# A change to a kernel

A Trainium2 kernel in raw Bass. Each change is traced through the code before it is run; then its result is given, and at the end why.

## The inputs

From the reference program:

~~~python
D_MODEL = 1024
BATCH = 1
SEQ = 512
DEPTH = 1
MLA_HEADS = 8
MLA_NOPE = 64
MLA_ROPE = 32
MLA_QK = MLA_NOPE + MLA_ROPE
MLA_V = 64
Q_LORA = 256
KV_LORA = 128
ROPE_THETA = 10000.0
Q_BLOCK = 128
RWKV_HEADS = 8
RWKV_HEAD = 64
RWKV_WIDTH = RWKV_HEADS * RWKV_HEAD
DECAY_LORA = 64
AAA_LORA = 64
GATE_LORA = 128
RWKV_SLAB = 3 * RWKV_WIDTH + DECAY_LORA + AAA_LORA + GATE_LORA
GN_EPS = 64e-5
IN_SIZES = (Q_LORA, KV_LORA, MLA_ROPE, RWKV_SLAB, D_MODEL, D_MODEL)
D_IN = sum(IN_SIZES)
N_EXPERTS = 32
TOP_K = 4
D_FF = D_MODEL
SWIGLU_LIMIT = 7.0
SWIGLU_ALPHA = 1.702
EXPERT_BLOCK = 128
NORM_EPS = 1e-6
kernel_name = 'hybrid_mla_rwkv7_moe_adaln'
~~~

The reference program's inputs, by name, type and shape:

~~~text
x: float32 [1, 512, 1024]
c: float32 [1, 1024]
positions: int32 [1, 512]
ada_w: float32 [1, 1024, 6144]
ada_b: float32 [1, 6144]
norm_mix_w: float32 [1, 1024]
norm_ffn_w: float32 [1, 1024]
w_in: float32 [1, 1024, 4256]
q_a_norm_w: float32 [1, 256]
w_q_up: float32 [1, 256, 768]
kv_a_norm_w: float32 [1, 128]
w_kv_up: float32 [1, 128, 1024]
q_norm_w: float32 [1, 96]
k_norm_w: float32 [1, 96]
w_o_mla: float32 [1, 512, 1024]
rwkv_mu: float32 [1, 1792]
rwkv_w0: float32 [1, 512]
rwkv_w2: float32 [1, 64, 512]
rwkv_a0: float32 [1, 512]
rwkv_a2: float32 [1, 64, 512]
rwkv_g2: float32 [1, 128, 512]
rwkv_k_k: float32 [1, 512]
rwkv_k_a: float32 [1, 512]
rwkv_r_k: float32 [1, 8, 64]
rwkv_ln_w: float32 [1, 512]
rwkv_ln_b: float32 [1, 512]
rwkv_w_o: float32 [1, 512, 1024]
w_out: float32 [1, 1024, 1024]
w_router: float32 [1, 1024, 32]
b_router: float32 [1, 32]
w_gate_up: float32 [1, 32, 1024, 2048]
b_gate_up: float32 [1, 32, 2048]
w_down: float32 [1, 32, 1024, 1024]
b_down: float32 [1, 32, 1024]
~~~

## The kernel

This version passes the check below. Parts that the changes do not touch are left out, as marked.

~~~python
import math
from contextlib import ExitStack
import concourse.bass as bass
from concourse import mybir
F32 = mybir.dt.float32
F32R = mybir.dt.float32r
BF16 = mybir.dt.bfloat16
I32 = mybir.dt.int32
U32 = mybir.dt.uint32
ALU = mybir.AluOpType
ACT = mybir.ActivationFunctionType
# ... lines 12 to 17 stand in the diff
HALF = ROPE // 2
Q_LORA, KV_LORA = 256, 128
WIDTH = 512
FT = WIDTH // P
MLA_IN = Q_LORA + KV_LORA + ROPE
SLAB = 3 * WIDTH + 256
GATES = MLA_IN + SLAB
NMU = SLAB // P
CH = 64
NCH = SEQ // CH
# ... lines 28 to 35 left out
RING = 3
# ... lines 37 to 46 left out
        self.sem, self.value, self.count = sem, {n: i + 1 for i, n in enumerate(names)}, 0
# ... lines 48 to 52 left out
    def at(self, name):
        return self.sem, self.value[name]
def names(fmt, n):
    return [fmt.format(i) for i in range(n)]
class Space:
    def __init__(self, nc, ctx, a):
        self.nc, self.ctx, self.a = nc, ctx, a
    def sb(self, ctx, **shapes):
        return [ctx.enter_context(self.nc.sbuf_tensor(f"sb_{name}", shape, dt)) for name, (shape, dt) in shapes.items()]
    def sem(self, ctx, name):
        return ctx.enter_context(self.nc.semaphore(name))
    def steps(self, ctx, name, order):
        return Steps(self.sem(ctx, name), order)
    def col(self, name, i=0):
        return self.cols[:, ROWS[name][0] + i:ROWS[name][0] + i + 1]
def ada_chunk(a, j, lo=0, hi=D):
    return a["ada_w"][0, lo:hi, 512 * j:512 * j + 512].rearrange("(k p) n -> p k n", p=P)
def ring_chunks(a):
# ... lines 71 to 73 left out
    chunks = [ada_chunk(a, ADA_ORDER[q]) for q in range(RING)]
# ... lines 75 to 80 left out
    return chunks
ADA0, LO, RKV, MLA, OA, OB, GA, GB, WOUT, N_CHUNKS = 0, 3, 4, 7, 8, 9, 10, 12, 14, 16
# ... lines 83 to 92 stand in the diff
ADA_ORDER = (0, 2, 1, 3)
# ... lines 94 to 107 stand in the diff
                      + [f"a{q}_{k}" for q in (0, 1) for k in accs] + ["mcol0", "gain0"] + [f"a2_{k}" for k in accs] + ["rstd"]
                      + [f"a3_{k}" for k in accs] + ["h0", "h2", "mcol1", "gain1", "h4", "h6"])
        act = g.steps(ctx, "a_act", ["sig", "mod0", "mod1", "sq0", "sq1", "sq2", "sq3", "std"] + names("xn{}", NT) + ["mod2", "mod3", "h1", "h3", "h5", "h7"])
        pe = g.steps(ctx, "a_pe", ["rows", "k0", "p0", "k1", "p1", "mcol0", "k2", "p2", "k3", "p3"] + names("h{}", HALF_K) + ["mcol1"] + names("h{}", KD)[HALF_K:])
        ps = g.ps
# ... lines 113 to 119 stand in the diff
            return chunk_loaded(g, q) if q < RING else (last_in, 16)
        @block.sync
        def _(sp):
            load_chunk(g, sp, 0)
            load_chunk(g, sp, 1)
            sp.wait_ge(*vec.at("rows"))
            for q in qs:
                j = ADA_ORDER[q]
                sp.dma_start(g.ada_b_rows[0:1, q, :], a["ada_b"][:, 512 * j:512 * j + 512]).then_inc(row_in[q], 16)
            sp.dma_start(g.x[:, :, :], a["x"][0].rearrange("(t p) d -> p t d", p=P)).then_inc(x_in, 16)
            load_chunk(g, sp, 2)
            sp.dma_start(g.ada_last[:, :, :], ada_chunk(a, ADA_ORDER[3])).then_inc(last_in, 16)
            for i in range(RING):
# ... lines 133 to 141 stand in the diff
            for name, (at, k) in ROWS.items():
                src = flat.get(name)
                if src is None:
                    src = a[name if name in a else "rwkv_" + name]
                sc.dma_start(g.stage[at:at + k, :], src.rearrange("a (k p) -> (a k) p", p=P)).then_inc(rows_in, 16)
            sc.wait_ge(*vec.at("cols"))
            sc.activation(g.sig[:, :], g.cols[:, 0:KD], ACT.Sigmoid).then_inc(*act("sig"))
            def small(dst, src):
# ... lines 150 to 159 left out
            def modulation(q):
                sc.wait_ge(*pe.at(f"p{q}"))
# ... lines 162 to 168 stand in the diff
            for t in range(NT):
                if t:
                    sc.wait_ge(*act.at(f"sq{t - 1}"))
                sc.activation(unused, g.x[:, t, :], ACT.Square, accum_out=g.ss[:, t:t + 1]).then_inc(*act(f"sq{t}"))
            sc.wait_ge(*act.at(f"sq{NT - 1}"))
            sc.wait_ge(g.eps_ready, 1)
# ... lines 175 to 181 stand in the diff
            feature(1)
            feature(3)
# ... lines 184 to 187 left out
        def _(ve):
# ... lines 189 to 195 left out
            ve.tensor_tensor(g.cond[:, :], g.cols[:, 0:KD], g.sig[:, :], ALU.mult).then_inc(*vec("cond"))
# ... lines 197 to 212 left out
            def gains(half):
                lo = HALF_K * half
                ve.wait_ge(*pe.at(f"mcol{half}"))
                ve.tensor_copy(g.mod1_cols[:, :].rearrange("p (s k) -> p s k", s=2)[:, :, lo:lo + HALF_K],
                               ps[0][:, 0:2 * KD].rearrange("p (s k) -> p s k", s=2)[:, :, lo:lo + HALF_K]).then_inc(*vec(f"mcol{half}"))
                ve.wait_ge(*vec.at(f"mcol{half}"))
                ve.scalar_tensor_tensor(g.gain[:, lo:lo + HALF_K], g.mod1_cols[:, KD + lo:KD + lo + HALF_K], 1.0, g.cols[:, at + lo:at + lo + HALF_K],
# ... lines 220 to 226 stand in the diff
            gains(0)
            accumulated(2)
            ve.wait_ge(*act.at("std"))
            ve.reciprocal(g.rstd[:, :], g.rstd[:, :]).then_inc(*vec("rstd"))
# ... lines 231 to 240 left out
        def _(te):
# ... lines 242 to 267 left out
            def features(k):
# ... lines 269 to 275 stand in the diff
            te.wait_ge(*vec.at("cols"))
# ... lines 277 to 289 left out
def make_constants(nc, g, pool, s):
# ... lines 291 to 304 left out
        for at in (slice(0, 64), slice(64, P)):
            step(pool.tensor_copy(dst[at, :], src[at, at]))
    whole = g.causal[:, :]
# ... lines 308 to 338 left out
    assert s.count <= N_CONSTS, s.count
# ... lines 340 to 346 stand in the diff
        flat = g.AR[:, :, :, :, :].rearrange("p i t x n -> p i (t x n)")
# ... lines 348 to 356 stand in the diff
        for name, n in (("front", 8), ("l0", 8), ("l1", 8), *((f"r{i}", 8) for i in f4), ("k0", 8)):
            late_at[name] = late_ops[done:done + n]
# ... lines 359 to 373 stand in the diff
        bank = {n: g.ps[j % 8] for j, n in enumerate(outs)}
        token = {"l0": (g.wa[:, :], 12), "l1": (g.sg[:, :], 13)}
# ... lines 376 to 378 left out
        def _(sp):
            def bias(j):
                sp.dma_start(bias_row[0:1, j % 2, :], g.a["ada_b"][:, 512 * (j + 4):512 * (j + 4) + 512]).then_inc(bias_in[j % 2], 16)
# ... lines 382 to 398 stand in the diff
                        sp.wait_ge(*pe.at(last))
# ... lines 400 to 405 stand in the diff
                j = outs.index(name)
                if j >= 8:
                    te.wait_ge(*(vec if outs[j - 8] in lerps else act).at(outs[j - 8]))
# ... lines 409 to 420 stand in the diff
                feature(f"k{i}", RKV + 1, i)
            te.wait_ge(*act.at("tanh"))
            for i in f4:
# ... lines 424 to 440 stand in the diff
        @block.scalar
        def _(sc):
            def own(name):
# ... lines 444 to 458 stand in the diff
                sc.activation(sw[:, i, :], bank[f"zw{i}"][:, :], ACT.Sigmoid, bias=g.col("w0", i)).then_inc(*act(f"zw{i}"))
                sc.wait_ge(*pe.at(f"za{i}"))
                sc.activation(al[:, i, :], bank[f"za{i}"][:, :], ACT.Sigmoid, bias=g.col("a0", i)).then_inc(*act(f"za{i}"))
            for i in f4:
# ... lines 463 to 473 stand in the diff
                sc.activation(ew[:, j, :], csum[:, j, :], ACT.Exp).then_inc(*act(f"ew{i}"))
                sc.wait_ge(*vec.at(f"Lp{i}"))
                sc.activation(sw[:, i, :], sw[:, i, :], ACT.Exp).then_inc(*act(f"ep{i}"))
                sc.activation(csum[:, j, :], csum[:, j, :], ACT.Exp, scale=-1.0).then_inc(*act(f"ei{i}"))
# ... lines 478 to 485 left out
            own("v3")
            exponentials(3)
# ... lines 488 to 498 stand in the diff
                    j, k = int(n[2]), int(n[3])
                    acc, before = late_acc[:, j % 2, :], bias_row[:, j % 2, :]
                    if k % 4 == 0:
                        h = 2 * j + k // 4
                        ve.wait_ge(late_in[h % 4], 16 * (h // 4 + 1))
# ... lines 504 to 522 left out
            for i in f4:
# ... lines 524 to 546 left out
                split = lambda x: x.rearrange("p (t n) -> p t n", t=NT)
# ... lines 548 to 561 left out
def phase_rwkv(nc, g):
    with ExitStack() as ctx:
# ... lines 564 to 625 left out
        vec = g.steps(ctx, "c_vec", vec_names)
        block = ctx.enter_context(nc.Block())
        ps = g.ps
# ... lines 629 to 645 left out
        def _(sp):
            sp.wait_ge(*pe.at("y"))
            sp.dma_start(g.w_q, g.a["w_q_up"][0].rearrange("(k p) n -> p k n", p=P)).then_inc(g.up_in, 16)
# ... lines 649 to 655 stand in the diff
                for u in range(UNITS):
# ... lines 657 to 686 left out
            for l in LEVELS:
# ... lines 688 to 691 left out
                for f in fts:
# ... lines 693 to 698 left out
                    for u in range(UNITS):
                        t, hh = unit(u)
# ... lines 701 to 854 left out
        def _(ve):
# ... lines 856 to 951 left out
                    ve.tensor_tensor(g.kr[:, :, :], g.kr[:, :, :], by_token(root_kv, ROPE), ALU.mult).then_inc(*vec("kr"))
# ... lines 953 to 960 left out
            def gated(f):
# ... lines 962 to 969 left out
            gated(3)
            ve.wait_ge(*pe.at(f"rs{NT - 1}"))
# ... lines 972 to 982 stand in the diff
        prob = g.qk[:, 0, :, :].rearrange("p h n -> p (h n)").rearrange("p (a n) -> p a n", n=SEQ)
# ... lines 984 to 995 left out
        vec = g.steps(ctx, "d_vec", ["ones"] + names("yn{}", FT)
                      + [x for t in ts for x in [f"{n}{t}" for n in ("red", "c1_", "s2_", "c2_", "s1_", "o1_", "o2_", "rk", "k0_", "k1_", "kr_")]
                         + ([f"tq{t - 1}0", f"tq{t - 1}1", f"fr{t - 1}", f"fs{t - 1}"] if t else []) + [f"rq{t}"]] + ["tq30", "tq31", "fr3", "fs3"]
                      + [x for u in units for x in ([f"ov{u - 3}"] if u >= 3 else []) + [f"mx{u}", f"ng{u}"] + ([f"rs{u - 1}"] if u else []) + ([f"md{late_after[u - 1]}"] if u - 1 in late_after else [])] + [f"rs{len(units) - 1}", f"ov{len(units) - 3}", f"ov{len(units) - 2}", f"ov{len(units) - 1}"])
        pool = g.steps(ctx, "d_pool", names("ya{}", FT) + ["g1", "g2"])
        outs = [f"{x}{t}" for t in ts for x in ("kv0_", "kv1_", "q0_", "q1_")]
# ... lines 1002 to 1010 left out
        block = ctx.enter_context(nc.Block())
        ps = g.ps
        last = len(units) - 1
        @block.sync
        def _(sp):
            for i, n in enumerate(("q_norm_w", "k_norm_w")):
                sp.dma_start(g.wcol[0:NOPE, i:i + 1], g.a[n][:, 0:NOPE].rearrange("a n -> n a"), allow_slow_non_contiguous=True).then_inc(cols_in, 16)
            load_chunk(g, sp, OA)
            sp.dma_start(ffn_row, g.a["norm_ffn_w"]).then_inc(ffn_in, 16)
            sp.wait_ge(*pe.at(f"q1_{NT - 1}"))
            load_chunk(g, sp, OB)
            sp.wait_ge(*pool.at("g2"))
            sp.dma_start(g.mod_rows, mod_row).then_inc(g.mod_out, 16)
            sp.wait_ge(g.mod_out, 16)
            load_chunk(g, sp, GA)
        @block.tensor
        def _(te):
# ... lines 1028 to 1075 left out
            def late_sum(j):
# ... lines 1077 to 1083 stand in the diff
            scores(0)
# ... lines 1085 to 1100 left out
        def _(po):
            for f in range(FT):
                po.wait_ge(*vec.at(f"yn{f}"))
                po.tensor_tensor(g.yT[:, f, :], g.Kt[:, f, :], g.bv[:, f, :], ALU.add).then_inc(*pool(f"ya{f}"))
            po.wait_ge(ffn_in, 16)
            po.wait_ge(*vec.at(f"md{LATE - 1}"))
            po.tensor_tensor(mod_row[:, 2, :], mod_row[:, 2, :], ffn_row, ALU.mult).then_inc(*pool("g1"))
            po.wait_ge(*pool.at("g1"))
            po.tensor_tensor(mod_row[:, 2, :], mod_row[:, 2, :], ffn_row, ALU.add).then_inc(*pool("g2"))
# ... lines 1110 to 1242 left out
            output(last)
# ... lines 1244 to 1251 stand in the diff
        tiles = [f"{x}{i}" for x in ("oa", "ob", "ga", "gb") for i in ks] + [f"w{t}{n}" for n in range(4) for t in ts]
# ... lines 1253 to 1271 stand in the diff
            sp.wait_ge(g.mod_out, 16)
            for i in range(2):
                sp.dma_start(g.mod_cols[:, i, :], g.mod_rows[0, 1 + i, :].rearrange("(k p) -> p k", p=P), allow_slow_non_contiguous=True).then_inc(cols_in, 16)
            sp.wait_ge(*vec.at("s7"))
            sp.dma_start(g.x[:, :, :], g.a["x"][0].rearrange("(t p) d -> p t d", p=P)).then_inc(rows_in, 16)
            sp.dma_start(g.mod[:, :, :], g.mod_rows.partition_broadcast(P).rearrange("p a r n -> p (a r) n")).then_inc(rows_in, 16)
        @block.tensor
        def _(te):
# ... lines 1280 to 1282 left out
            def product(name, pairs, cols=SEQ):
                j = tiles.index(name)
                if j >= 8:
                    te.wait_ge(*reader[tiles[j - 8]].at(tiles[j - 8]))
                for n, (lhsT, rhs) in enumerate(pairs):
                    mm = te.matmul(bank[name][:, 0:cols], lhsT, rhs, start=(n == 0), stop=(n == len(pairs) - 1))
                mm.then_inc(*pe(name))
            for x, o, src in (("a", OA, g.oT), ("b", OB, g.yT)):
# ... lines 1291 to 1296 stand in the diff
                    te.wait_ge(*vec.at(f"p{n}"))
                    at = slice(P * (i % 2), P * (i % 2) + P)
                    w_hi, w_lo = g.g_hi[:, n % 2, :, at], g.g_lo[:, n % 2, :, at]
# ... lines 1300 to 1304 left out
            for k in ks:
                w_hi, w_lo = g.g_hi[:, 0, k, :], g.g_lo[:, 0, k, :]
# ... lines 1307 to 1317 left out
            for n in range(1, 4):
                te.wait_ge(*vec.at(f"p{8 + n}"))
                w_hi, w_lo = g.g_hi[:, n % 2, :, :], g.g_lo[:, n % 2, :, :]
# ... lines 1321 to 1324 left out
        def piece_of(n):
            chunk, half = pieces[n]
# ... lines 1327 to 1332 stand in the diff
        def _(sc):
            def split_hi(n):
                sc.wait_ge(*chunk_loaded(g, pieces[n][0]))
                if n >= 2:
                    sc.wait_ge(*pe.at(through[n - 2]))
                sc.copy(g.g_hi[:, n % 2, :, :], piece_of(n)).then_inc(*act(f"p{n}"))
# ... lines 1339 to 1345 left out
            def branch(i):
                sc.wait_ge(*pe.at(f"oa{i}"))
                sc.copy(merged[:, i, :], bank[f"oa{i}"][:, :]).then_inc(*act(f"oa{i}"))
            def merged_hi(i):
                sc.wait_ge(*vec.at(f"m{i}"))
# ... lines 1351 to 1358 stand in the diff
            for i in range(4, 8):
# ... lines 1360 to 1388 left out
        def _(ve):
# ... lines 1390 to 1399 stand in the diff
            def gate(x, dst, i):
                ve.wait_ge(*act.at(f"{x}{i}"))
                ve.wait_ge(*(vec.at(f"ob{i}") if x == "gb" else act.at(f"oa{i}")))
                ve.tensor_tensor(dst[:, i, :], g.gated[:, i % 2, :], dst[:, i, :], ALU.mult).then_inc(*vec(f"{x}{i}"))
# ... lines 1404 to 1442 left out
        self.sem, self.place, self.n, self.done = sem, {s: i + 1 for i, s in enumerate(order)}, len(order), 0
# ... lines 1444 to 1450 left out
    def at(self, name, turn):
        return self.sem, self.n * turn + (self.n + self.place[name])
# ... lines 1453 to 1455 left out
SLOTS, UP, DOWN = 12, 8, 4
# ... lines 1457 to 1467 left out
    po.indirect_dma_start(out=g.x_slot[0:CAP, :], out_offset=None, in_=g.h2_rows[:, :], in_offset=bass.IndirectOffsetOnAxis(ap=at, axis=0),
                          bounds_check=SEQ - 1, oob_is_err=False).then_inc(g.x_in, 16)
def add_rows(g, po, at, sem):
    po.indirect_dma_start(out=g.out[0], out_offset=bass.IndirectOffsetOnAxis(ap=at, axis=0), in_=g.y[0:CAP, :], in_offset=None,
                          bounds_check=SEQ - 1, oob_is_err=False, compute_op=ALU.add).then_inc(sem, 16)
# ... lines 1473 to 1490 left out
        whole, part = (rows[:, 2048 + 128 * i:2176 + 128 * i].rearrange("p (t e) -> p t e", t=NT) for i in range(2))
# ... lines 1492 to 1495 left out
        ss, rstd = rows[:, 2720:2724], rows[:, 2724:2728]
# ... lines 1497 to 1506 left out
        vec = g.steps(ctx, "f_vec", ["ss"] + [f"h{k}" for k in ks[0::2]] + ["rstd", "merge", "c", "lgT", "lg0", "lg"]
                      + names("max{}", NT) + names("mi{}", NT) + ["idx", "neg", "choice", "mask", "mask2", "later4",
                         "b0", "b1", "b2", "b3", "b4", "part", "whole", "spread", "base", "rank", "placed", "place", "place_i", "slot_i", "job_i", "slot_f", "job_f"]
                      + [f"{x}{h}" for h in range(2) for x in ("in_slot", "in_job", "in_tok")]
                      + ["inv", "prob", "prob_hi", "prob_lo", "in_hi", "js", "jg", "goal", "tok", "in_lo", "je", "lt", "table", "tab", "nb", "prob0", "prob_of"])
# ... lines 1512 to 1514 left out
        block = ctx.enter_context(nc.Block())
        ps = g.ps
        @block.sync
        def _(sp):
            sp.dma_start(wide_bias, g.a["b_gate_up"][0][:, 0:512 * G]).then_inc(bias_in, 16)
            sp.dma_start(narrow_bias, g.a["b_gate_up"][0][:, 512 * G:]).then_inc(bias_in, 16)
            for t in ts:
                sp.dma_start(g.b_down[N_EXP * t:N_EXP * t + N_EXP, :], g.a["b_down"][0]).then_inc(down_in, 16)
            for k in ks[:4]:
                load_up(g, sp, k, slice(0, 1), k)
            for t in ts:
                sp.wait_ge(*act.at(f"xr{t}"))
                sp.dma_start(g.h2_rows[P * t:P * t + P, :], h2[:, t, :]).then_inc(g.h2_out, 16)
            sp.wait_ge(*act.at("bias_up"))
            sp.dma_start(g.bias_rows[:, 0:512 * G], wide_bias).then_inc(g.bias_out, 16)
            sp.dma_start(g.bias_rows[:, 512 * G:], narrow_bias).then_inc(g.bias_out, 16)
            for k in ks[4:]:
                load_up(g, sp, k, slice(0, 1), k)
            sp.wait_ge(down_in, 16 * NT)
            sp.wait_ge(g.h2_out, 16 * NT)
            sp.wait_ge(*pe.at("lgT"))
        @block.gpsimd
        def _(po):
            po.memset(g.in_slot[:, :, CAP:P].bitcast(F32), 0.0).then_inc(*pool("no_slot"))
            po.wait_ge(*pool.at("no_slot"))
            po.memset(g.x_slot[:, :], 0.0).then_inc(*pool("x_slot"))
            po.wait_ge(*pool.at("x_slot"))
            po.wait_ge(g.h2_out, 16 * NT)
            po.wait_ge(*vec.at("tok"))
            gather_rows(g, po, g.row_of[0:CAP, 0:1])
            po.tensor_tensor(chosen, choice, wide(g.prob[:, :, :]), ALU.mult).then_inc(*pool("chosen"))
            po.wait_ge(*pool.at("chosen"))
            po.tensor_tensor(weight[:, :, :], chosen[:, :, 0, :], chosen[:, :, 1, :], ALU.add).then_inc(*pool("w1"))
            for name, k, then in (("w1", 2, "w2"), ("w2", 3, "weight")):
                po.wait_ge(*pool.at(name))
                po.tensor_tensor(weight[:, :, :], weight[:, :, :], chosen[:, :, k, :], ALU.add).then_inc(*pool(then))
# ... lines 1551 to 1647 left out
            ve.tensor_reduce(ss, g.squares[:, :, :], AX_X, ALU.add).then_inc(*vec("ss"))
# ... lines 1649 to 1685 left out
            then(ve.tensor_scalar(whole, part, ROUND, ROUND, ALU.add, ALU.subtract), "whole")
# ... lines 1687 to 1728 left out
            ve.tensor_copy(g.table[0:1, 1:1 + JOBS], ps[6][0:1, 0:JOBS]).then_inc(*vec("tab"))
# ... lines 1730 to 1740 left out
        ps = g.ps
# ... lines 1742 to 1744 left out
        vec = Turns(g.sem(ctx, "m_vec"), ["aT", "ad0", "ad1", "ad2", "uc0", "ac0", "uc1", "ac1", "uc2", "ac2", "row", "xl", "share", "goal", "yw", "y"])
# ... lines 1746 to 1759 left out
        gate = g.mod[:, 3, :]
        bias_units = [(t, n) for n in range(2) for t in ts]
        block = ctx.enter_context(nc.Block())
# ... lines 1763 to 2080 left out
def decoder_layer(nc, a, out):
    with ExitStack() as ctx:
        g = Space(nc, ctx, a)
        g.out = out
        g.chunks = ring_chunks(a)
# ... lines 2086 to 2090 left out
        g.ps = [ctx.enter_context(nc.psum_tensor(f"bank{i}", [P, 512], F32)) for i in range(8)]
        g.small_in, g.eps_ready = g.sem(ctx, "small_in"), g.sem(ctx, "eps_ready")
        g.mod_out = g.sem(ctx, "mod_out")
        g.mod_parts = nc.dram_tensor("mod_parts", (LATE, P, 512), F32, kind="Internal").ap()
# ... lines 2095 to 2111 stand in the diff
            g.cT = first[:, 4096 - 3 * SEQ:4096].rearrange("p (j n) -> p j n", j=3)
# ... lines 2113 to 2115 left out
            g.trig = spare[:, 192:320].rearrange("p (j t n) -> p j t n", j=2, t=NT)
# ... lines 2117 to 2127 stand in the diff
            g.oT = g.Bt
# ... lines 2129 to 2164 left out
~~~

## The check

Each version is built for the chip and then run in the instruction-level simulator with its race detector on. The run must end, and the outputs must be finite and agree with the reference within bounds. A version can fail by a data race, a semaphore race, a deadlock, NaN or inf, wrong values, a read of memory that it has not written, or a refusal by the build. The simulator fills memory that was never written with NaN and refuses most reads of bytes that still belong to an earlier tile.

## Change 1, to the kernel above

~~~diff
--- before.py
+++ after.py
@@ -12,6 +12,7 @@
 AX_X = mybir.AxisListType.X
 P = 128
 SEQ, D = 512, 1024
+SBUF_END = 229344
 NT, KD = SEQ // P, D // P
 HEADS, NOPE, ROPE, DV = 8, 64, 32, 64
 QK = NOPE + ROPE
@@ -83,10 +84,16 @@
 def slot(g, i):
     k, n = g.chunks[i].shape[1:]
     return g.ring[:, i % RING, 0:k * n].rearrange("p (k n) -> p k n", k=k)
+def low_slot(g, i):
+    k, n = g.chunks[i].shape[1:]
+    return g.ring_r[:, i % RING, 0:k * n].rearrange("p (k n) -> p k n", k=k)
 def load_chunk(g, eng, i):
     eng.dma_start(slot(g, i), g.chunks[i]).then_inc(g.ring_in[i % RING], 16)
 def chunk_loaded(g, i):
     return g.ring_in[i % RING], 16 * (i // RING + 1)
+def late_place(g, h):
+    buf = (g.x, g.mod)[h // 2]
+    return buf[:, 2 * (h % 2):2 * (h % 2) + 2, :].rearrange("p a (b n) -> p (a b) n", n=512)
 PE_K = 4
 LATE = 8
 STRIP = 32
@@ -94,14 +101,15 @@
 def phase_adaln(nc, g):
     a = g.a
     with ExitStack() as ctx:
-        (g.stage, g.sig, g.rep, g.ada_b_rows, g.ada_sum, g.mod1, g.xn, g.ss, g.rstd, g.mod1_cols, g.gain, g.ada_last) = g.sb(
+        (g.stage, g.sig, g.rep, g.ada_b_rows, g.ada_sum, g.mod1, g.ss, g.rstd, g.mod1_cols, g.gain, g.ada_last) = g.sb(
             ctx, stage=([N_ROWS, P], F32), sig=([P, KD], F32), rep=([P, PE_K, P], F32),
             ada_b_rows=([P, 4, 512], F32), ada_sum=([P, 2, 512], F32), mod1=([P, 4, 512], F32),
-            xn=([P, NT, D], F32), ss=([P, NT], F32), rstd=([P, NT], F32),
+            ss=([P, NT], F32), rstd=([P, NT], F32),
             mod1_cols=([P, 2 * KD], F32), gain=([P, KD], F32), ada_last=([P, KD, 512], F32))
         rows_in, x_in, last_in = (g.sem(ctx, n) for n in ("rows_in", "x_in", "last_in"))
         row_in = [g.sem(ctx, f"ada_row_in{i}") for i in range(4)]
         pool_s = g.steps(ctx, "a_consts", names("c{}", N_CONSTS))
+        first = g.steps(ctx, "a_first", ["hi0", "hi1", "lo0", "lo1"])
         accs, qs, ks = range(PE_K, KD), range(4), range(KD)
         HALF_K = KD // 2
         vec = g.steps(ctx, "a_vec", ["rows", "cols", "cond"] + names("r{}", PE_K)
@@ -113,7 +121,8 @@
         block = ctx.enter_context(nc.Block())
         bank_of = (4, 5, 6, 7, 4, 5, 6, 7)
         reader_of = ["h0", "h1", "h2", "h3"]
-        unused = g.hT[:, 0:2, :].rearrange("p a n -> p (a n)")
+        unused = g.yT[:, 0:2, :].rearrange("p a n -> p (a n)")
+        xn = g.mod
         def weights(q):
             return slot(g, q) if q < RING else g.ada_last[:, :, :]
         def loaded(q):
@@ -133,9 +142,19 @@
                 sp.wait_ge(*pe.at(f"k{i}"))
                 sp.wait_ge(*vec.at(f"a{i}_{KD - 1}"))
                 load_chunk(g, sp, i + RING)
+            sp.wait_ge(*act.at(f"xn{NT - 1}"))
+            for h in range(2):
+                sp.dma_start(late_place(g, h), ada_chunk(a, 4, 512 * h, 512 * h + 512)).then_inc(g.late_in[h], 16)
         @block.gpsimd
         def _(pool):
             make_constants(nc, g, pool, pool_s)
+            pool.wait_ge(*chunk_loaded(g, LO))
+            for i in range(2):
+                pool.tensor_copy(g.first_hi[:, i], slot(g, LO)[:, :, P * i:P * i + P]).then_inc(*first(f"hi{i}"))
+            for i in range(2):
+                pool.wait_ge(*first.at(f"hi{i}"))
+                raw = slot(g, LO)[:, :, P * i:P * i + P]
+                pool.tensor_tensor(low_slot(g, LO)[:, :, P * i:P * i + P], raw, g.first_hi[:, i].bitcast(F32), ALU.subtract).then_inc(*first(f"lo{i}"))
         @block.scalar
         def _(sc):
             flat = {"c": a["c"], "mu": a["rwkv_mu"], "r_k": a["rwkv_r_k"][0].rearrange("h n -> (h n)").unsqueeze(0)}
@@ -162,7 +181,7 @@
                 sc.copy(g.mod1[:, q, :], ps[1 + q % 3][:, :]).then_inc(*act(f"mod{q}"))
             def feature(k):
                 sc.wait_ge(*pe.at(f"h{k}"))
-                sc.activation(g.hT[:, k, :], ps[bank_of[k]][:, :], ACT.Identity, bias=g.mod1_cols[:, k:k + 1], scale=g.gain[:, k:k + 1]).then_inc(*act(f"h{k}"))
+                sc.activation(g.h32[:, k, :], ps[bank_of[k]][:, :], ACT.Identity, bias=g.mod1_cols[:, k:k + 1], scale=g.gain[:, k:k + 1]).then_inc(*act(f"h{k}"))
             modulation(0)
             modulation(1)
             sc.wait_ge(x_in, 16)
@@ -175,7 +194,7 @@
             sc.activation(g.rstd[:, :], g.ss[:, :], ACT.Sqrt, bias=g.eps[:, 0:1], scale=1.0 / D).then_inc(*act("std"))
             sc.wait_ge(*vec.at("rstd"))
             for t in range(NT):
-                sc.activation(g.xn[:, t, :], g.x[:, t, :], ACT.Copy, scale=g.rstd[:, t:t + 1]).then_inc(*act(f"xn{t}"))
+                sc.activation(xn[:, t, :], g.x[:, t, :], ACT.Copy, scale=g.rstd[:, t:t + 1]).then_inc(*act(f"xn{t}"))
             modulation(2)
             modulation(3)
             sc.wait_ge(*vec.at("gain0"))
@@ -220,7 +239,7 @@
                                         ALU.add, ALU.mult).then_inc(*vec(f"gain{half}"))
             def feature(k):
                 ve.wait_ge(*pe.at(f"h{k}"))
-                ve.tensor_scalar(g.hT[:, k, :], ps[bank_of[k]][:, :], g.gain[:, k:k + 1], g.mod1_cols[:, k:k + 1],
+                ve.tensor_scalar(g.h32[:, k, :], ps[bank_of[k]][:, :], g.gain[:, k:k + 1], g.mod1_cols[:, k:k + 1],
                                  ALU.mult, ALU.add).then_inc(*vec(f"h{k}"))
             accumulated(0)
             accumulated(1)
@@ -269,7 +288,7 @@
                 if k >= HALF_K:
                     te.wait_ge(*(act if k % 2 else vec).at(reader_of[k - HALF_K]))
                 for t in range(NT):
-                    mm = te.transpose(ps[bank_of[k]][:, P * t:P * t + P], g.xn[:, t, P * k:P * k + P], g.ident[:, :])
+                    mm = te.transpose(ps[bank_of[k]][:, P * t:P * t + P], xn[:, t, P * k:P * k + P], g.ident[:, :])
                 mm.then_inc(*pe(f"h{k}"))
             modulation(0)
             modulation(1)
@@ -340,7 +359,7 @@
 def phase_project(nc, g):
     with ExitStack() as ctx:
         tile = ([P, SEQ], F32)
-        (g.wa, g.sg, g.not_mu, g.ka, g.rn) = g.sb(ctx, wa=tile, sg=tile, not_mu=([P, NMU], F32), ka=tile, rn=tile)
+        (g.w_hi, g.wa, g.sg, g.not_mu, g.ka, g.rn) = g.sb(ctx, w_hi=([P, 3, KD, P], F32R), wa=tile, sg=tile, not_mu=([P, NMU], F32), ka=tile, rn=tile)
         quarter = lambda buf, i: buf[:, 2 * i:2 * i + 2, :].rearrange("p a (b n) -> p (a b) n", n=SEQ)
         sw, al, rk = quarter(g.x, 0), quarter(g.x, 1), quarter(g.mod, 0)
         csum, ew = quarter(g.mod, 1)[:, 0:2, :], quarter(g.mod, 1)[:, 2:4, :]
@@ -348,9 +367,11 @@
         squares, norms = flat[:, :, 0:SEQ], flat[:, :, SEQ:2 * SEQ]
         f4 = range(FT)
         HALVES = range(2 * LATE)
-        staged = [buf[:, 2 * i:2 * i + 2, :].rearrange("p a (b n) -> p (a b) n", n=512) for buf in (g.x, g.mod) for i in range(2)]
+        staged = [late_place(g, h) for h in range(4)]
         late_acc, bias_row = g.v[:, 0:2, :], g.v[:, 2:4, :]
-        late_in = [g.sem(ctx, f"late_in{i}") for i in range(4)]
+        late_in = g.late_in
+        mla_hi = g.ring_r[:, (RKV + 1) % RING, 0:KD * MLA_IN].rearrange("p (k n) -> p k n", k=KD)
+        tiles = [f"{x}{i}" for x in "rkv" for i in f4]
         bias_in = [g.sem(ctx, f"late_bias_in{i}") for i in range(2)]
         late_ops = [f"ad{j}{k}" for j in range(LATE) for k in range(KD)]
         late_at, done = {}, 0
@@ -359,15 +380,17 @@
             done += n
         assert done == len(late_ops)
         outs = ["l0", "l1"] + [f"r{i}" for i in f4] + [f"k{i}" for i in f4] + [f"{x}{i}" for i in f4 for x in ("zw", "za")]
-        outs += [f"{x}{i}" for x in ("g", "ss", "v", "m", "bo") for i in f4]
+        outs += [f"{x}{i}" for x in ("ss", "v", "m", "g", "bo") for i in f4]
         pe = g.steps(ctx, "b_pe", outs)
         exps = [[f"{x}{i}" for x in ("ew", "ep", "ei")] for i in f4]
-        act = g.steps(ctx, "b_act", outs[:6] + ["tanh", "sigg"] + outs[6:18] + names("sq{}", 4) + outs[18:26] + exps[0] + exps[1]
-                      + ["v0", "v1"] + exps[2] + ["v2", "v3"] + exps[3] + names("m{}", 4))
+        act = g.steps(ctx, "b_act", ["hh1", "hh3", "hh5", "hh7", "w0", "w1", "w2", "l0", "l1"] + [x for i in f4 for x in (f"r{i}", f"w{i + 3}")] + ["tanh", "sigg"]
+                      + [x for i in f4 for x in [f"k{i}"] + ([f"w{i + 7}"])] + outs[10:18] + names("sq{}", 4) + outs[18:22] + ["w11", "wm"] + exps[0] + exps[1]
+                      + ["v0", "v1"] + exps[2] + ["v2", "v3"] + exps[3] + names("m{}", 4) + names("g{}", 4))
+        pool = g.steps(ctx, "b_pool", names("w{}", 12) + ["wm"])
         lerps = outs[:10] + names("v{}", 4)
         def forms(i):
             return [f"{x}{i}" for x in ("ld", "L", "Lp", "nm", "rn", "kk", "ka", "k2", "rk", "R", "A", "kb", "B", "K", "wc")]
-        vec = g.steps(ctx, "b_vec", ["not_mu", "no_bias"] + late_at["front"] + [x for n in lerps[:10] for x in [n] + late_at.get(n, [])] + names("kk0{}", 4)
+        vec = g.steps(ctx, "b_vec", ["hh0", "hh2", "no_bias", "hh4", "hh6", "not_mu"] + names("hl{}", KD) + late_at["front"] + [x for n in lerps[:10] for x in [n] + late_at.get(n, [])] + names("kk0{}", 4)
                       + [x for i in f4 for x in forms(i) + ({1: ["v0", "v1"], 2: ["v2", "v3"]}.get(i, []))]
                       + names("bv{}", 4))
         block = ctx.enter_context(nc.Block())
@@ -382,17 +405,19 @@
             def part(j):
                 sp.wait_ge(*vec.at(f"ad{j}{KD - 1}"))
                 sp.dma_start(g.mod_parts[j], late_acc[:, j % 2, :]).then_inc(g.parts_out[j % 2], 16)
+            for h in range(2, 4):
+                sp.dma_start(staged[h], ada_chunk(g.a, 5, 512 * h - 1024, 512 * h - 512)).then_inc(late_in[h], 16)
             sp.wait_ge(*vec.at("no_bias"))
-            for h in HALVES:
+            bias(0)
+            bias(1)
+            for h in HALVES[4:]:
                 j, rows = h // 2, 512 * (h % 2)
                 if h % 2 == 0:
-                    if j >= 2:
-                        sp.wait_ge(*vec.at(f"ad{j - 2}0"))
+                    sp.wait_ge(*vec.at(f"ad{j - 2}0"))
                     bias(j)
-                if h >= 4:
-                    sp.wait_ge(*vec.at(f"ad{j - 2}{4 * (h % 2) + 3}"))
+                sp.wait_ge(*vec.at(f"ad{j - 2}{4 * (h % 2) + 3}"))
                 sp.dma_start(staged[h % 4], ada_chunk(g.a, j + 4, rows, rows + 512)).then_inc(late_in[h % 4], 16)
-                if h >= 4 and h % 2:
+                if h % 2:
                     part(j - 2)
                 for at, chunk, last in ((5, RKV + 2, "l1"), (11, MLA, "r3")):
                     if h == at:
@@ -400,6 +425,9 @@
                         load_chunk(g, sp, chunk)
             part(LATE - 2)
             part(LATE - 1)
+            sp.wait_ge(*vec.at(f"hl{KD - 1}"))
+            for i, buf in enumerate(g.low):
+                sp.dma_start(g.h_lo_rows[i], buf[:, :, :].bitcast(F32)).then_inc(g.lo_out, 16)
         @block.tensor
         def _(te):
             def product(name, pairs, cols=SEQ):
@@ -409,12 +437,26 @@
                 for n, (lhsT, rhs) in enumerate(pairs):
                     mm = te.matmul(bank[name][:, 0:cols], lhsT, rhs, start=(n == 0), stop=(n == len(pairs) - 1))
                 mm.then_inc(*pe(name))
+            def split(hi, lo, k):
+                return (hi, g.hT[:, k, :]), (hi, g.h_lo[k]), (lo, g.hT[:, k, :])
             def feature(name, chunk, i):
-                te.wait_ge(*chunk_loaded(g, chunk))
-                w = slot(g, chunk)
-                product(name, [(w[:, k, P * i:P * i + P], g.hT[:, k, :]) for k in range(KD)])
+                n = tiles.index(name)
+                te.wait_ge(*pool.at(f"w{n}"))
+                lo = low_slot(g, chunk)[:, :, P * i:P * i + P]
+                product(name, [x for k in range(KD) for x in split(g.w_hi[:, n % 3, k, :], lo[:, k, :], k)])
+            first_lo = [low_slot(g, LO)[:, :, P * i:P * i + P] for i in range(2)]
             for i in range(2):
-                feature(f"l{i}", LO, i)
+                for k in range(KD):
+                    if i == 0:
+                        te.wait_ge(*(act if k % 2 else vec).at(f"hh{k}"))
+                    te.matmul(bank[f"l{i}"][:, :], g.first_hi[:, i, k, :], g.hT[:, k, :], start=(k == 0), stop=False)
+                    te.matmul(bank[f"l{i}"][:, :], first_lo[i][:, k, :], g.hT[:, k, :], start=False, stop=False)
+            for i in range(2):
+                for k in range(KD):
+                    if i == 0:
+                        te.wait_ge(*vec.at(f"hl{k}"))
+                    mm = te.matmul(bank[f"l{i}"][:, :], g.first_hi[:, i, k, :], g.h_lo[k], start=False, stop=(k == KD - 1))
+                mm.then_inc(*pe(f"l{i}"))
             for i in f4:
                 feature(f"r{i}", RKV, i)
             for i in f4:
@@ -424,17 +466,20 @@
                 at = slice(P * i, P * i + P)
                 product(f"zw{i}", [(g.w_lo[0:64, at], g.wa[0:64, :])])
                 product(f"za{i}", [(g.w_lo[64:P, at], g.wa[64:P, :])])
-            te.wait_ge(*act.at("sigg"))
-            for i in f4:
-                product(f"g{i}", [(g.w_g[:, P * i:P * i + P], g.sg[:, :])])
             for i in f4:
                 te.wait_ge(*act.at(f"sq{i}"))
                 product(f"ss{i}", [(g.head_ones[:, :], squares[:, i, :])])
             for i in f4:
                 feature(f"v{i}", RKV + 2, i)
-            te.wait_ge(*chunk_loaded(g, MLA))
+            te.wait_ge(*pool.at("wm"))
+            mla_lo = low_slot(g, MLA)
             for t in range(NT):
-                product(f"m{t}", [(g.hT[:, k, P * t:P * t + P], slot(g, MLA)[:, k, :]) for k in range(KD)], MLA_IN)
+                at = slice(P * t, P * t + P)
+                product(f"m{t}", [x for k in range(KD) for x in ((g.hT[:, k, at], mla_hi[:, k, :]), (g.hT[:, k, at], mla_lo[:, k, :]),
+                                                                (g.h_lo[k][:, at], mla_hi[:, k, :]))], MLA_IN)
+            te.wait_ge(*act.at("sigg"))
+            for i in f4:
+                product(f"g{i}", [(g.w_g[:, P * i:P * i + P], g.sg[:, :])])
             for i in f4:
                 te.wait_ge(*vec.at(f"rk{i}"))
                 product(f"bo{i}", [(g.head_ones[:, :], rk[:, i, :])])
@@ -444,15 +489,29 @@
                 dst, mu = token[name]
                 sc.wait_ge(*pe.at(name))
                 sc.activation(dst, bank[name][:, :], ACT.Copy, scale=g.not_mu[:, mu:mu + 1]).then_inc(*act(name))
+            def split_hi(n):
+                chunk, i = RKV + n // FT, n % FT
+                sc.wait_ge(*chunk_loaded(g, chunk))
+                if n >= 3:
+                    sc.wait_ge(*pe.at(tiles[n - 3]))
+                sc.copy(g.w_hi[:, n % 3, :, :], slot(g, chunk)[:, :, P * i:P * i + P]).then_inc(*act(f"w{n}"))
+            for k in range(1, KD, 2):
+                sc.copy(g.hT[:, k, :], g.h32[:, k, :]).then_inc(*act(f"hh{k}"))
+            for n in range(3):
+                split_hi(n)
             sc.wait_ge(*vec.at("not_mu"))
-            for n in lerps[:6]:
-                own(n)
+            own("l0")
+            own("l1")
+            for i in f4:
+                own(f"r{i}")
+                split_hi(i + 3)
             sc.wait_ge(*vec.at("l0"))
             sc.activation(g.wa[0:64, :], g.wa[0:64, :], ACT.Tanh).then_inc(*act("tanh"))
             sc.wait_ge(*vec.at("l1"))
             sc.activation(g.sg[:, :], g.sg[:, :], ACT.Sigmoid).then_inc(*act("sigg"))
-            for n in lerps[6:10]:
-                own(n)
+            for i in f4:
+                own(f"k{i}")
+                split_hi(i + 7)
             sc.wait_ge(*vec.at(late_ops[-1]))
             for i in f4:
                 sc.wait_ge(*pe.at(f"zw{i}"))
@@ -463,11 +522,12 @@
                 sc.wait_ge(*vec.at(f"kk0{i}"))
                 sc.activation(squares[:, i, :], g.Bt[:, i, :], ACT.Square).then_inc(*act(f"sq{i}"))
             for i in f4:
-                sc.wait_ge(*pe.at(f"g{i}"))
-                sc.copy(g.gate[:, i, :], bank[f"g{i}"][:, :]).then_inc(*act(f"g{i}"))
-            for i in f4:
                 sc.wait_ge(*pe.at(f"ss{i}"))
                 sc.activation(norms[:, i, :], bank[f"ss{i}"][:, :], ACT.Sqrt).then_inc(*act(f"ss{i}"))
+            split_hi(11)
+            sc.wait_ge(*chunk_loaded(g, MLA))
+            sc.wait_ge(*pe.at("k3"))
+            sc.copy(mla_hi, slot(g, MLA)).then_inc(*act("wm"))
             def exponentials(i):
                 j = i % 2
                 sc.wait_ge(*vec.at(f"L{i}"))
@@ -488,11 +548,33 @@
             for t in range(NT):
                 sc.wait_ge(*pe.at(f"m{t}"))
                 sc.copy(g.mla_in[:, t, :], bank[f"m{t}"][:, 0:MLA_IN]).then_inc(*act(f"m{t}"))
+            sc.wait_ge(g.lo_out, 32)
+            for i in f4:
+                sc.wait_ge(*pe.at(f"g{i}"))
+                sc.copy(g.gate[:, i, :], bank[f"g{i}"][:, :]).then_inc(*act(f"g{i}"))
+        @block.gpsimd
+        def _(po):
+            for n in range(len(tiles)):
+                chunk, i = RKV + n // FT, n % FT
+                po.wait_ge(*act.at(f"w{n}"))
+                raw = slot(g, chunk)[:, :, P * i:P * i + P]
+                po.tensor_tensor(low_slot(g, chunk)[:, :, P * i:P * i + P], raw, g.w_hi[:, n % 3, :, :].bitcast(F32), ALU.subtract).then_inc(*pool(f"w{n}"))
+            po.wait_ge(*act.at("wm"))
+            po.tensor_tensor(low_slot(g, MLA), slot(g, MLA), mla_hi.bitcast(F32), ALU.subtract).then_inc(*pool("wm"))
         @block.vector
         def _(ve):
             at = ROWS["mu"][0]
+            def hidden_hi(k):
+                ve.tensor_copy(g.hT[:, k, :], g.h32[:, k, :]).then_inc(*vec(f"hh{k}"))
+            hidden_hi(0)
+            hidden_hi(2)
+            ve.memset(bias_row, 0.0).then_inc(*vec("no_bias"))
+            hidden_hi(4)
+            hidden_hi(6)
             ve.tensor_scalar(g.not_mu[:, :], g.cols[:, at:at + NMU], -1.0, 1.0, ALU.mult, ALU.add).then_inc(*vec("not_mu"))
-            ve.memset(bias_row, 0.0).then_inc(*vec("no_bias"))
+            for k in range(KD):
+                ve.wait_ge(*(act if k % 2 else vec).at(f"hh{k}"))
+                ve.tensor_tensor(g.h_lo[k], g.h32[:, k, :], g.hT[:, k, :].bitcast(F32), ALU.subtract).then_inc(*vec(f"hl{k}"))
             ve.wait_ge(*vec.at("no_bias"))
             def late(name):
                 for n in late_at.get(name, []):
@@ -649,7 +731,7 @@
             sp.dma_start(g.w_kv, g.a["w_kv_up"][0]).then_inc(g.up_in, 16)
             for i in pair:
                 sp.wait_ge(g.parts_out[i], 16 * LATE // 2)
-            sp.dma_start(slot(g, GA), g.mod_parts.rearrange("j p n -> p j n")).then_inc(g.late_in, 16)
+            sp.dma_start(slot(g, GA), g.mod_parts.rearrange("j p n -> p j n")).then_inc(g.parts_in, 16)
         @block.tensor
         def _(te):
             def blocks(out, lhsT, rhs):
@@ -972,11 +1054,11 @@
             ve.wait_ge(*vec.at("yg3"))
 def phase_mla(nc, g):
     with ExitStack() as ctx:
-        (g.qk, g.sqk, g.rope, g.v_tok, g.ssn, g.stat, g.wcol) = g.sb(
-            ctx, qk=([P, 2, 2 * HEADS, QK], F32), sqk=([P, 2 * HEADS, QK], F32), rope=([P, 2, 4, HEADS, HALF], F32),
-             v_tok=([P, NT, HEADS * DV], F32),
+        (g.sqk, g.rope, g.ssn, g.stat, g.wcol) = g.sb(
+            ctx, sqk=([P, 2 * HEADS, QK], F32), rope=([P, 2, 4, HEADS, HALF], F32),
              ssn=([P, NT, 2 * HEADS], F32), stat=([P, 4, NT * HEADS], F32), wcol=([P, 2], F32))
-        g.o_tok, g.probT = g.Kt, g.bv[:, 0:2, :]
+        g.o_tok, g.probT, g.v_tok = g.Kt, g.bv[:, 0:2, :], g.gate
+        g.qk = g.AR[:, :, :, :, :].rearrange("p f t x n -> p (f t x n)")[:, 0:4 * HEADS * QK].rearrange("p (a h n) -> p a h n", a=2, h=2 * HEADS)
         qkT = [buf[0:QK, :, :].rearrange("p a (b n) -> p (a b) n", n=SEQ) for buf in (g.x, g.mod)]
         inv2, kr_ss, bias_q, bias_k, root_kv, scale_v = (g.small[:, i, :] for i in range(6))
         fq = g.stat[:, 3, :]
@@ -1077,7 +1159,7 @@
                 if j:
                     te.wait_ge(*vec.at(f"md{j - 1}"))
                 else:
-                    te.wait_ge(g.late_in, 16)
+                    te.wait_ge(g.parts_in, 16)
                 te.matmul(ps[7][0:1, :], g.ones[:, 0:1], parts[:, j, :], start=True, stop=True).then_inc(*pe(f"md{j}"))
             te.wait_ge(*vec.at("tq31"))
             te.wait_ge(*act.at("tq33"))
@@ -1244,8 +1326,9 @@
 def phase_output(nc, g):
     with ExitStack() as ctx:
         piece = ([P, 2, KD, 256], F32R)
-        whole = ([P, KD, SEQ], F32R)
-        (g.g_hi, g.g_lo, g.l_hi, g.l_lo, g.gated) = g.sb(ctx, g_hi=piece, g_lo=piece, l_hi=whole, l_lo=whole, gated=([P, 2, 512], F32))
+        (g.g_hi, g.g_lo, g.gated) = g.sb(ctx, g_hi=piece, g_lo=piece, gated=([P, 2, 512], F32))
+        g.l_hi, g.l_lo = g.hT, g.h_lo_back
+        lo_back, lo_rounded = g.sem(ctx, "h_lo_back"), g.sem(ctx, "h_lo_rounded")
         merged, sig_b = (buf[:, :, :].rearrange("p a (b n) -> p (a b) n", n=SEQ) for buf in (g.x, g.mod))
         ks, ts = range(KD), range(NT)
         rows_in, cols_in, gain_done = (g.sem(ctx, n) for n in ("rows_back", "mod_cols_in", "gain_done"))
@@ -1253,19 +1336,22 @@
         pieces = [(GA + i // 2, i % 2) for i in range(4)] + [(GB + i // 2, i % 2) for i in range(4)] + [(WOUT + i // 2, i % 2) for i in range(4)]
         through = [f"g{x}{2 * i + 1}" for x in "ab" for i in range(4)] + [f"w3{n}" for n in range(4)]
         pe = g.steps(ctx, "e_pe", tiles)
-        act = g.steps(ctx, "e_act", names("hT{}", 2) + names("oa{}", 4) + ["p0"] + names("oa{}", 8)[4:] + ["p1"]
+        act = g.steps(ctx, "e_act", names("oa{}", 4) + ["p0"] + names("oa{}", 8)[4:] + ["p1"]
                       + [x for i in range(4) for x in (f"ga{2 * i}", f"ga{2 * i + 1}", f"p{i + 2}")]
                       + [x for i in range(3) for x in (f"gb{2 * i}", f"gb{2 * i + 1}", f"p{i + 6}")]
                       + ["gb6", "m0", "gb7"] + names("m{}", 8)[1:] + ["p9", "p10"] + [f"sq{t}0" for t in ts] + ["p11"] + [f"sq{t}{n}" for n in (1, 2, 3) for t in ts])
         both = [x for i in ks[:-1] for x in ((f"gb{i}", f"m{i}") + ((f"p{6 + i // 2}",) if i % 2 else ()))] + ["s0", "gb7", "m7"]
         evens = [x for n in range(4) for t in ts for x in ([f"w{t}{n}", f"x_w{t}{n}"] + (["p11"] if (t, n) == (0, 2) else []))]
-        vec = g.steps(ctx, "e_vec", names("hT{}", 2) + names("ob{}", 4) + ["p0"] + names("ob{}", 8)[4:] + ["p1"]
+        vec = g.steps(ctx, "e_vec", names("ob{}", 4) + ["p0"] + names("ob{}", 8)[4:] + ["p1"]
                       + [x for i in range(4) for x in (f"ga{2 * i}", f"ga{2 * i + 1}", f"p{i + 2}")] + both + names("s{}", 8)[1:] + ["p9", "p10"] + evens)
         block = ctx.enter_context(nc.Block())
         bank = {n: g.ps[j % 8] for j, n in enumerate(tiles)}
         reader = {n: (act if n[0] == "g" or n[:2] == "oa" else vec) for n in tiles}
         @block.sync
         def _(sp):
+            sp.wait_ge(g.lo_out, 32)
+            for i in range(2):
+                sp.dma_start(g.h32[:, FT * i:FT * i + FT, :], g.h_lo_rows[i]).then_inc(lo_back, 16)
             for i, s, last in ((OA, pe, "oa7"), (OB, pe, "ob7"), (GA, vec, "p1"), (GA + 1, vec, "p3"), (GB, vec, "p5")):
                 sp.wait_ge(*s.at(last))
                 load_chunk(g, sp, i + RING)
@@ -1291,6 +1377,7 @@
                 te.wait_ge(*chunk_loaded(g, o))
                 for i in ks:
                     product(f"o{x}{i}", [(slot(g, o)[:, k, P * i:P * i + P], src[:, k, :]) for k in range(FT)])
+            te.wait_ge(lo_rounded, 4)
             for x in "ab":
                 for i in ks:
                     n = 4 * (x == "b") + i // 2
@@ -1327,6 +1414,9 @@
             return slot(g, chunk)[:, :, 256 * half:256 * half + 256]
         @block.gpsimd
         def _(po):
+            po.wait_ge(lo_back, 32)
+            for i in range(4):
+                po.tensor_copy(g.l_lo[:, 2 * i:2 * i + 2, :], g.h32[:, 2 * i:2 * i + 2, :]).then_inc(lo_rounded, 1)
             po.wait_ge(cols_in, 32)
             po.tensor_tensor(g.w_gain[:, :, :], g.w_router[:, :, :], g.mod_cols[:, 1, :].unsqueeze(2).broadcast_to([P, KD, N_EXP]), ALU.mult).then_inc(gain_done, 1)
         @block.scalar
@@ -1351,8 +1441,6 @@
                 if i == 0:
                     sc.wait_ge(*pe.at("gb7"))
                 sc.copy(g.l_hi[:, i, :], merged[:, i, :]).then_inc(*act(f"m{i}"))
-            for i in range(2):
-                sc.copy(g.l_hi[:, 4 * i:4 * i + 4, :], g.hT[:, 4 * i:4 * i + 4, :]).then_inc(*act(f"hT{i}"))
             for i in range(4):
                 branch(i)
             split_hi(0)
@@ -1390,10 +1478,6 @@
             def split_lo(n):
                 ve.wait_ge(*act.at(f"p{n}"))
                 ve.tensor_tensor(g.g_lo[:, n % 2, :, :], piece_of(n), g.g_hi[:, n % 2, :, :].bitcast(F32), ALU.subtract).then_inc(*vec(f"p{n}"))
-            for i in range(2):
-                at = slice(4 * i, 4 * i + 4)
-                ve.wait_ge(*act.at(f"hT{i}"))
-                ve.tensor_tensor(g.l_lo[:, at, :], g.hT[:, at, :], g.l_hi[:, at, :].bitcast(F32), ALU.subtract).then_inc(*vec(f"hT{i}"))
             def branch(i):
                 ve.wait_ge(*pe.at(f"ob{i}"))
                 ve.tensor_copy(sig_b[:, i, :], bank[f"ob{i}"][:, :]).then_inc(*vec(f"ob{i}"))
@@ -2095,17 +2179,34 @@
         g.parts_out = [g.sem(ctx, f"parts_out{i}") for i in range(2)]
         g.mod_rows = nc.dram_tensor("mod_rows", (1, 4, D), F32, kind="Internal").ap()
         g.ring_in = [g.sem(ctx, f"ring_in{i}") for i in range(RING)]
+        g.h_lo_rows = nc.dram_tensor("h_lo_rows", (2, P, FT, SEQ), F32, kind="Internal").ap()
         with ExitStack() as mixer:
-            (g.ring, g.cond, g.hT, g.eye64, g.gram_mask, g.causal, g.chunk_mask, g.level_mask, g.by_head, g.from_head, g.qk_w, g.freq, g.pos,
+            ring_at = SBUF_END - nc.sbuf_bytes_remaining
+            (g.ring, g.yT, g.Bt, g.gate, g.AR) = g.sb(mixer, ring=([P, RING, 4096], F32), yT=([P, FT, SEQ], F32), Bt=([P, FT, SEQ], F32),
+                                                      gate=([P, FT, SEQ], F32), AR=([P, FT, NT, 2, P], F32))
+            sizes = 4 * RING * 4096, 4 * FT * SEQ, 4 * FT * SEQ, 4 * FT * SEQ
+            yT_at, Bt_at, gate_at, AR_at = (ring_at + sum(sizes[:i + 1]) for i in range(4))
+            def rounded(name, at, shape):
+                return nc.alloc_sbuf_tensor_at(f"sb_{name}", shape, F32R, offset=at)
+            g.ring_r = rounded("ring_r", ring_at, [P, RING, 4096])
+            low = rounded("low_a", yT_at, [P, FT, SEQ]), rounded("low_b", gate_at, [P, FT, SEQ])
+            g.low = low
+            g.h_lo = [buf[:, k, :] for buf in low for k in range(FT)]
+            g.first_hi = rounded("first_hi", Bt_at, [P, 2, KD, P])
+            g.h_lo_back = rounded("h_lo_back", AR_at, [P, KD, SEQ])
+            (g.cond, g.hT, g.eye64, g.gram_mask, g.causal, g.chunk_mask, g.level_mask, g.by_head, g.from_head, g.qk_w, g.freq, g.pos,
              g.w_lo, g.w_g) = g.sb(
-                mixer, ring=([P, RING, 4096], F32), cond=([P, KD], F32), hT=([P, KD, SEQ], F32), eye64=([P, 64], F32), gram_mask=([P, 2, 64], F32),
+                mixer, cond=([P, KD], F32), hT=([P, KD, SEQ], F32R), eye64=([P, 64], F32), gram_mask=([P, 2, 64], F32),
                 causal=([P, P], F32), chunk_mask=([P, SEQ], F32), level_mask=([P, 6, 64], F32), by_head=([P, FT, STRIP], F32),
                 from_head=([P, FT, P], F32), qk_w=([P, 2, QK], F32), freq=([P, HALF], F32), pos=([P, NT], I32),
                 w_lo=([P, WIDTH], F32), w_g=([P, WIDTH], F32))
+            g.h32 = g.AR[:, :, :, :, :].rearrange("p f t x n -> p (f t x n)").rearrange("p (k n) -> p k n", k=KD)
+            g.late_in = [g.sem(mixer, f"late_in{i}") for i in range(4)]
             phase_adaln(nc, g)
-            (g.mla_in, g.yT, g.tab, g.kr, g.small, g.ss2) = g.sb(mixer, mla_in=([P, NT, MLA_IN], F32), yT=([P, FT, SEQ], F32),
+            (g.mla_in, g.tab, g.kr, g.small, g.ss2) = g.sb(mixer, mla_in=([P, NT, MLA_IN], F32),
                  tab=([P, 4, NT, HALF], F32), kr=([P, NT, ROPE], F32), small=([P, 6, NT], F32), ss2=([P, 2, NT], F32))
-            g.up_in, g.late_in = g.sem(mixer, "up_weights_in"), g.sem(mixer, "late_parts_in")
+            g.up_in, g.parts_in = g.sem(mixer, "up_weights_in"), g.sem(mixer, "late_parts_in")
+            g.lo_out = g.sem(mixer, "h_lo_out")
             first = g.ring[:, OB % RING, :]
             g.w_q = first[:, 0:2 * HEADS * QK].rearrange("p (k n) -> p k n", k=2)
             g.w_kv = first[:, 2 * HEADS * QK:2 * HEADS * QK + HEADS * (NOPE + DV)]
@@ -2117,11 +2218,10 @@
             g.krt = spare[:, 320:704].rearrange("p (i t n) -> p i t n", i=6, t=NT)
             g.posf = spare[:, 704:708]
             g.junk = spare[:, 1024:1024 + NT * (Q_LORA + KV_LORA)].rearrange("p (t n) -> p t n", t=NT)
-            (g.Bt,) = g.sb(mixer, Bt=([P, FT, SEQ], F32))
             to_mla = mixer.enter_context(ExitStack())
             (g.Kt, g.bv) = g.sb(to_mla, Kt=([P, FT, SEQ], F32), bv=([P, FT, SEQ], F32))
             rwkv = mixer.enter_context(ExitStack())
-            (g.AR, g.v, g.gate, g.w_end) = g.sb(rwkv, AR=([P, FT, NT, 2, P], F32), v=([P, FT, SEQ], F32), gate=([P, FT, SEQ], F32), w_end=([P, FT, NCH], F32))
+            (g.v, g.w_end) = g.sb(rwkv, v=([P, FT, SEQ], F32), w_end=([P, FT, NCH], F32))
             phase_project(nc, g)
             phase_rwkv(nc, g)
             rwkv.close()
~~~

### Trace

1. The hunks, in order.
   - SBUF_END = 229344 is added, with `low_slot` and `late_place`.
   - In adaln, `xn` moves onto `g.mod`, `unused` onto yT, and the features onto `g.h32` (AR). SP preloads late halves 0 and 1. Pool splits chunk LO into `first_hi` (Bt) and an in-place low part.
   - In project, a `w_hi` ring of three is added, together with hi/lo products, the `mla_hi` alias, reordered `outs`, new act/pool/vec steps, and a spill of `h_lo` to DRAM.
   - In rwkv, `late_in` becomes `parts_in`.
   - In mla, `qk` sits on AR and `v_tok` on gate.
   - In output, `l_hi` = hT, and `l_lo` = `h_lo_back` (AR), reloaded from DRAM and rounded by Pool.
   - In the decoder, allocations move and F32R aliases are placed at computed offsets.

2. Aliases. `ring_at = SBUF_END - nc.sbuf_bytes_remaining` is taken just before the five-tensor allocation. Sizes are 49152, then 8192 three times, so yT is at +49152, Bt +57344, gate +65536, AR +73728. All are multiples of 32, so no padding falls between them. 229344 is 224 KiB less 32 bytes. Does it equal the allocator's end? The allocator's lines are not printed; nothing printed contradicts it. `first_hi` is 2·8·128·4 = 8192 bytes, exactly Bt. `h_lo_back` is 16384, exactly AR. `low_a` and `low_b` are 8192 each. The extents match.

3. Space in project: 90112 (the five) + 16384 hT + 32768 x and mod + about 12800 constants + 8300 + 16384 Kt and bv + 8320 + `w_hi` 12288 + 8248 is near 205600, below the usable space of about 208 KiB by more than 5 KiB before small outer tensors. The adaln set is smaller. Output drops 32768 and gains 24576.

4. Adaln, x and mod. xn goes to `g.mod`, read by the transposes in the same block. The SP write into `g.x` waits `act.at(f"xn{NT - 1}")`, value of the last xn; squares and xn all run earlier on ScalarE, which the Trainium skill describes as strict FIFO. Halves 0 and 1 are both in `g.x`, so xn in mod is untouched. Halves 2 and 3 (mod) are issued in project, after the block. That ordering holds.

5. Adaln, Pool. `chunk_loaded(g, LO)`: LO = 3, slot 0, value 32. Chunk 0 gave 16 before PE `k0`, and chunk 3 is issued after that. hi0, hi1 write Bt; lo0 waits hi0, lo1 waits hi1. The subtraction is in place, element for element, on disjoint column ranges. All operands are SBUF, legal for GpSimd. No other engine uses slot 0 until project.

6. Project, first products. PE waits hh0..hh7 on alternating engines, then hl0..hl7. Vector order hh0, hh2, no_bias, hh4, hh6, not_mu, hl0..7 equals the step list. ScalarE order hh1, hh3, hh5, hh7, w0, w1, w2, l0, l1 also equals it. l0 and l1 groups are open together, but in banks 0 and 1, so one start cannot clear the other's bits. Chunk 6 overwrites slot 0 only after PE `l1`; that last matmul follows all `first_lo` reads. Bt is rewritten at kk0, after the lerps that read l0 and l1.

7. `w_hi` ring. n = 0: slot 0, chunk 4. n = 3: waits PE `tiles[0]` = r0, and r0 itself waited pool w0, so Pool's read is done too. n = 7: chunk 5, waits k0, after act k0. n = 8: chunk 6, waits k1; chunk 6 is issued at h = 5, after ad07 and l1. n = 11: waits v0, whose low part is pool w8, already released. Pool rewrites raw columns after act `w{n}` has read them. Emission r0,w3,…,r3,w6, tanh, sigg, k0,w7,…,k3,w10 matches the list.

8. Does the late pipeline close on itself? SP at h = 11 waits ad37, then PE r3 before loading MLA into slot 1. r3 needs w3, which needs r0. Vector up to ad5 (after r2) needs halves through 11, all issued by then. ad6 and ad7 follow r3 and k0, with halves 12..15 issued after the r3 wait. `late_in[h % 4]` values 16·(h//4+1): first 16s for slots 0, 1 come from adaln and for 2, 3 from project's start. No cycle appears.

9. PSUM order. New indices: ss 18–21, v 22–25, m 26–29, g 30–33, bo 34–37. ss0 waits zw0 on act; v0 waits zw2; m0 waits ss0; g0 waits v0 on vec; bo0 waits m0. Act ends m0..m3, g0..g3, so bo does not need g. `wm` precedes the exponentials, and PE reaches m after v3, which needs w11, also before. Vector's v0 comes after forms(1), fed by exps 0 and 1. The chain is finite.

10. `mla_hi` lies in slot 2, 8·416 = 3328 of 4096 words, over chunk 5. Act waits PE `k3`; k0..k3 all completed in issue order. Pool's `wm` subtracts in slot 1 after MLA arrived (48) and after act wm. PE waits pool wm. Where `spare` lies is left out; nothing in the printed project code uses it.

11. AR and gate. squares writes AR after kk0, later on vector than every hl read of h32; act's own hh reads are covered by the same wait, since vector waited for them before its hl steps. gate is `low_b`: act writes it after `sc.wait_ge(g.lo_out, 32)`, covering both spills, and after PE g, issued after the last `h_lo` read in m3. The spill waits hl7 and uses `bitcast(F32)`, so no cast on SP's DMA, which the Trainium skill reserves for GpSimd. `g.lo_out` exists before phase_project.

12. Mla. qk needs 4·8·96 = 3072 words of AR's 4096; `a=2, h=16` gives the former shape. AR and gate formerly belonged to `rwkv`, closed before mla, so mla never read their old contents. `parts_in` has one 16 increment and a matching wait.

13. Output. SP reloads 2 × [P, 4, 512] into h32 after lo_out; Pool waits 32, rounds four pairs of k in place, each adding 1; PE waits 4 before ga0. `l_hi` is hT, rounded by ScalarE and VectorE. Merged overwrites hT only after PE gb7, and the l_lo writes follow m{i}. The removed hT steps vanish from both lists. F32R operands under `ring_r`, hT, `h_lo` and `h_lo_back` are each written as F32R before a matmul.

14. Values: hi·hi + hi·lo + lo·hi is kept in every split, so only lo·lo is lost, within fp32-like accuracy.

15. The riskiest new access is act's write of gate over `low_b`; the line `sc.wait_ge(g.lo_out, 32)` with the wait on PE g closes it. What remains open is the offset arithmetic against the unseen allocator. No printed line fails, so the forecast is a pass.

Verdict before the run: it passes the check (chance of passing: 77 in 100).

### Result

The version passed the check.

## Why change 1 passed

A near version read memory that it had not written, or went out of bounds:

~~~text
RuntimeError: Attempt to read data for sbuf tensor sb_yT (id: 23) accessed memory that's potentially conflicting with
  - sb_low_a_50 (line 2190, 
~~~

From that version to this one:

~~~diff
--- before.py
+++ after.py
@@ -427,6 +427,6 @@
             part(LATE - 1)
             sp.wait_ge(*vec.at(f"hl{KD - 1}"))
-            for i, buf in enumerate((g.yT, g.gate)):
-                sp.dma_start(g.h_lo_rows[i], buf[:, :, :]).then_inc(g.lo_out, 16)
+            for i, buf in enumerate(g.low):
+                sp.dma_start(g.h_lo_rows[i], buf[:, :, :].bitcast(F32)).then_inc(g.lo_out, 16)
         @block.tensor
         def _(te):
@@ -2191,4 +2191,5 @@
             g.ring_r = rounded("ring_r", ring_at, [P, RING, 4096])
             low = rounded("low_a", yT_at, [P, FT, SEQ]), rounded("low_b", gate_at, [P, FT, SEQ])
+            g.low = low
             g.h_lo = [buf[:, k, :] for buf in low for k in range(FT)]
             g.first_hi = rounded("first_hi", Bt_at, [P, 2, KD, P])
~~~

The change lays F32R tensors over F32 ones at the same bytes: `low_a` starts at `yT_at` and `low_b` at `gate_at`. VectorE writes the low half of the hidden state through `g.h_lo[k]`, which is cut from `low`. The easiest place to break is the later spill to DRAM, because SP can reach those bytes under either name.

The near version spilled `(g.yT, g.gate)`. Its message says that the read "for sbuf tensor sb_yT" touched memory "potentially conflicting with" `sb_low_a_50`. The rule, from the check's description and this message, is that most reads of bytes through a tensor are refused while those bytes still belong to another tensor laid over them. The order was already right in both versions, through `sp.wait_ge(*vec.at(f"hl{KD - 1}"))`; only the name was wrong.

The passing version keeps the pair with `g.low = low`. It reads `buf[:, :, :].bitcast(F32)` from `g.low`, so reader and writer share one tensor. The bitcast makes source and destination both F32. The Trainium skill's DMA page says a float32r source is read as float32 anyway; whether the spill passes without the bitcast was not run.

`gate` is safe because ScalarE first waits for both spills with `sc.wait_ge(g.lo_out, 32)` and for the PE products `g{i}`, which are issued after the last `h_lo` read, and then writes it under its own name.

On a chip. No chip run of this version is shown, and a pass in the simulator leaves that open.

The trace in hindsight. Steps 2 and 11 carry the forecast: the overlay extents, and the spill with its waits on `hl7` and `lo_out`. Step 11 quoted `bitcast(F32)` as the point of the spill and did not ask under which name the bytes are read; that is the point the near version's run shows to matter. Step 13 came close with "each written as F32R", but only for matmul operands.

The pass settles step 2's doubt about `SBUF_END`, as far as the simulator's checks reach, and shows that the layout of step 3 fits, though not that its approximate sum is exact. Step 10 left the place of `spare` open because its lines are left out, and part of step 13 on the later `l_lo` writes rests on left-out lines; the pass found no fault in either.

To carry over. When a change lays a second tensor over existing SBUF bytes, check for each read, DMAs included, which tensor name last wrote those bytes, since for most reads a correct wait does not satisfy this checker if the read uses the other name.
